# A change to a kernel

A Trainium2 kernel in raw Bass. Each change is traced through the code before it is run; then its result is given, and at the end why.

## The inputs

From the reference program:

~~~python
D_MODEL = 2048
BATCH = 1
SEQ = 256
DEPTH = 1
CHUNK = 64
HEAD_DIM = 128
SWA_Q_HEADS = 8
SWA_KV_HEADS = 2
WINDOW = 128
WINDOW_CHUNKS = WINDOW // CHUNK
SB_HEADS = 8
SB_BLOCK = 128
DN_HEADS = 8
DN_CONV = 4
SWA_Q_W = SWA_Q_HEADS * HEAD_DIM
SWA_KV_W = SWA_KV_HEADS * HEAD_DIM
SB_W = SB_HEADS * HEAD_DIM
DN_W = DN_HEADS * HEAD_DIM
IN_WIDTHS = (SWA_Q_W, SWA_KV_W, SWA_KV_W,
             SB_W, SB_W, SB_W,
             3 * DN_W, DN_HEADS, DN_HEADS, DN_W,
             D_MODEL, D_MODEL, D_MODEL)
N_IN = sum(IN_WIDTHS)
N_GROUPS = 4
EXPERTS_PER_GROUP = 8
N_EXPERTS = N_GROUPS * EXPERTS_PER_GROUP
TOP_K = 2
D_EXPERT = 512
MOE_BLOCK = 128
PLE_DIM = 256
kernel_name = "hybrid_swa_stickbreak_gdn_hiermoe"
~~~

The reference program's inputs, by name, type and shape:

~~~text
x: float32 [1, 256, 2048]
p: float32 [1, 1, 256, 256]
mix_norm: float32 [1, 2048]
w_in: float32 [1, 2048, 14864]
swa_q_norm: float32 [1, 128]
swa_k_norm: float32 [1, 128]
swa_sinks: float32 [1, 8]
sb_q_norm: float32 [1, 128]
sb_k_norm: float32 [1, 128]
dn_conv: float32 [1, 4, 3072]
dn_a_log: float32 [1, 8]
dn_dt_bias: float32 [1, 8]
dn_out_norm: float32 [1, 128]
w_branch_a: float32 [1, 1024, 2048]
w_branch_b: float32 [1, 1024, 2048]
w_branch_c: float32 [1, 1024, 2048]
w_out: float32 [1, 2048, 2048]
ffn_norm: float32 [1, 2048]
w_group: float32 [1, 2048, 4]
b_group: float32 [1, 4]
w_router: float32 [1, 2048, 32]
b_router: float32 [1, 32]
w_e_gate: float32 [1, 32, 2048, 512]
w_e_up: float32 [1, 32, 2048, 512]
w_e_down: float32 [1, 32, 512, 2048]
ple_norm: float32 [1, 2048]
w_ple_gate: float32 [1, 2048, 2048]
w_ple_proj: float32 [1, 256, 2048]
~~~

## The kernel

This version passes the check below. Parts that the changes do not touch are left out, as marked.

~~~python
import concourse.bass as bass
from concourse import mybir
# ... lines 3 to 9 stand in the diff
ds = bass.ds
P = 128
D = 2048
KT = D // P
S = 256
TT = S // P
CH = 64
NCH = S // CH
NH = 8
SWQ, SWK, SWV = 0, 1024, 1280
SBQ, SBK, SBV = 1536, 2560, 3584
DNQ, DNK, DNV, DNAB, DNZ = 4608, 5632, 6656, 7680, 7696
GATE = 8720
N_IN = GATE + 3 * D
# ... lines 24 to 30 stand in the diff
BIG = 1e30
F_NGC, F_BETA, F_BEG, F_KD, F_SINK, F_CONV = 0, 2, 4, 6, 8, 9
NF = 21
SMALL, LATE = 11, 9
EXP_LN_SET = 6
PAIRS, PRO = 4, 4
# ... lines 37 to 41 left out
def out_units(n):
    return range(NG_U + 4 * n, NG_U + 4 * n + 4)
# ... lines 44 to 49 left out
def hybrid_trunk(nc, x, p, mix_norm, w_in, swa_q_norm, swa_k_norm, swa_sinks, sb_q_norm, sb_k_norm, dn_conv,
                 dn_a_log, dn_dt_bias, dn_out_norm, w_branch_a, w_branch_b, w_branch_c, w_out, ffn_norm, w_group,
                 b_group, w_router, b_router, w_e_gate, w_e_up, w_e_down, ple_norm, w_ple_gate, w_ple_proj, out):
    ctx = ExitStack()
    with ctx:
        def sb(name, shape, dt=F32):
# ... lines 56 to 65 stand in the diff
            base[f"ufull{b}"] = (f"full{b}", 16 * (1 + 2 * NH))
        base["u_hi"], base["u_lo"] = ("w_hi", PRO + 8 * NH), ("v_lo", 4 * NH + 2)
        for b in PL_PIECE:
            base[f"plfull{b}"] = (f"mfull{b}", 16 * (NE // 2 if b < 2 else NE))
        def sem(name):
            name = base.get(name, (name, 0))[0]
            if name not in sems:
                sems[name] = ctx.enter_context(nc.semaphore(name))
            return sems[name]
        def event(name, n):
            name, before = base.get(name, (name, 0))
            return sem(name), n + before
# ... lines 78 to 80 left out
        x_tok = sb("x_tok", [P, TT, D])
        xnT_at = -(-nc.sbuf_base // 32) * 32
        xnT = sb("xnT", [P, KT, S])
        mo_at = -(-nc.sbuf_base // 32) * 32
        mo = sb("mo", [P, 10240])
# ... lines 86 to 90 left out
        slot = [ring[:, 2048 * s:2048 * s + 2048].rearrange("p (t n) -> p t n", t=KT) for s in range(8)]
        arenas = [[ring, 16384, 24576], [mo, 0, 4096]]
        places = {}
# ... lines 94 to 107 left out
        pT = tmp(384)
# ... lines 109 to 115 left out
        abw, abT = r_dn.rearrange("p (t n) -> p t n", t=KT), r_sw
        v_sb = v_sb.rearrange("p (t n) -> p t n", t=TT)
        vt_sw = vt_sw.rearrange("p (g n) -> p g n", g=2)
        raw_sb = sb("raw_sb", [P, 2, S])
        raw_dn = sb("raw_dn", [P, 3, 3 + S])
        kT_sw = sb("kT_sw", [P, 2, S])
# ... lines 122 to 128 left out
        rb = sb("rb", [P, 64])
        gains = sb("gains", [P, 8])
        ng, ngf, ngp, ngr = (sb(n, [P, KT]) for n in ("ng", "ngf", "ngp", "ngr"))
        rs2 = sb("rs2", [P, 8])
# ... lines 133 to 135 left out
        ident, ones, nones, negL, upper = (sb(n, [P, P]) for n in ("ident", "ones", "nones", "negL", "upper"))
        scan_masks = sb("scan_masks", [P, 4 * P])
        capdn, nmask, cumc, sufc = (scan_masks[:, P * i:P * i + P] for i in range(4))
        pin = scan_masks[:].rearrange("p (j n) -> p j n", j=2)
        capsb, masksw = sb("capsb", [P, 3, P]), sb("masksw", [P, 3, P])
# ... lines 141 to 158 stand in the diff
        lT = raw_sb[0:NG + NE, 1, :]
        tail = mo[:, 8704:10240]
        selw = tail[:, 1408:1472].rearrange("p (t s) -> p t s", t=TT)
        xw = tail[:, 0:512].rearrange("p (t s) -> p t s", t=KT)
        sw = tail[:, 512:768].rearrange("p (t s) -> p t s", t=TT)
# ... lines 164 to 167 left out
        h_tok = hp[:, :].rearrange("p (t k c) -> p t k c", t=TT, k=KT)
# ... lines 169 to 182 left out
        uh, ul = ([w[:].rearrange("p t n -> p (t n)").rearrange("p (k n) -> p k n", k=4) for w in ws] for ws in (wh, wl))
        oh = nc.alloc_sbuf_tensor_at("oh", [P, 3, NH, S], F32R, offset=ring_at + 4 * 16384)
        ol = nc.alloc_sbuf_tensor_at("ol", [P, 3, NH, S], F32R, offset=mo_at + 4 * 4096)
        mh = nc.alloc_sbuf_tensor_at("mh", [P, KT, S], F32R, offset=mo_at)
        ml = nc.alloc_sbuf_tensor_at("ml", [P, KT, S], F32R, offset=hp_at)
# ... lines 188 to 200 left out
        bank = [ctx.enter_context(nc.psum_tensor(f"bank{i}", [P, 512], F32)) for i in range(8)]
# ... lines 202 to 222 left out
        def _(sp):
# ... lines 224 to 258 left out
            def unit_load(u):
# ... lines 260 to 266 left out
                else:
                    for i in range(12):
                        n, b = i // 3, i % 3
                        if u in gate_units(i):
                            k = 4 * (u - gate_units(i)[0])
                            of = w_in_v[:, k:k + 4, GATE + b * D + 512 * n:GATE + b * D + 512 * n + 512]
                        if u in branch_units(i):
                            k = 4 * (u - branch_units(i)[0])
                            of = w_br_v[b][:, k:k + 4, 512 * n:512 * n + 512]
# ... lines 276 to 311 left out
            def later_pieces(h, odd, skip_up=False):
                e = 2 * h + odd
                first = isinstance(h, int) and h == 0
                if not first:
                    before = blocks_before(e - 1)
                    for i in range(3):
                        if skip_up and i == 2:
                            continue
                        sp.wait_ge(*event(f"mused{i}", before))
                        expert_piece(i, e, odd).then_inc(sem(f"mfull{i + 6 * odd}"), 16)
                before = blocks_before(e)
                if first:
                    sp.wait_ge(*event("mused2", before))
                    expert_piece(2, e + 1).then_inc(sem("mfull2"), 16)
                for i in range(3, 6):
                    sp.wait_ge(*event(f"mused{i}" if i < 5 else "y_mm", before))
# ... lines 328 to 334 left out
            before = blocks_before(NE - 1)
            blocks = before + sp.value_load(jobs[0:1, 0, NE - 1:NE], min_val=0, max_val=7) + 1
            for u in range(NPL):
                if u < 4:
                    sp.wait_ge(*event(f"mused{PL_PIECE[u]}", before if u < 2 else blocks))
# ... lines 340 to 343 left out
            for n in range(4):
                for t in range(TT):
                    sp.wait_ge(*event("result", 2 * n + t + 1))
                    sp.dma_start(out_v[:, t, n * 512:n * 512 + 512], x_tok[:, t, n * 512:n * 512 + 512])\
                      .then_inc(sem("stored"), 16)
            sp.wait_ge(*event("stored", 16 * 8))
# ... lines 350 to 356 stand in the diff
            pool.memset(nones[:], -1.0)
            pool.memset(capsb[:], 0.0)
            pool.memset(capdn, 0.0)
            pool.memset(masksw[:], 0.0)
            pool.memset(row_cols, 0.0)
            pool.drain()
            pool.tensor_copy(iota[:], ioi).then_inc(sem("iota"), 1)
            sel_(out=ident[:], in_=ident[:], compare_op=ALU.not_equal, fill=1.0, base=0, pattern=[[-1, P]],
                 channel_multiplier=1).then_inc(sem("ident"), 1)
            sel_(out=negL[:], in_=nones[:], compare_op=ALU.is_ge, fill=0.0, base=0, pattern=[[-1, P]], channel_multiplier=1)
            sel_(out=upper[:], in_=ones[:], compare_op=ALU.is_gt, fill=0.0, base=0, pattern=[[1, P]], channel_multiplier=-1)
            for b in (0, 2):
                sel_(out=capsb[:, b, :], in_=capsb[:, b, :], compare_op=ALU.is_gt, fill=-BIG, base=0,
                     pattern=[[1, P]], channel_multiplier=-1)
# ... lines 371 to 375 left out
            pool.memset(masksw[CH:P, 1, CH:P], -BIG)
            pool.drain()
            pool.memset(masksw[0:CH, 0, CH:P], -BIG)
            pool.memset(masksw[0:CH, 2, CH:P], -BIG)
# ... lines 380 to 387 stand in the diff
                pool.tensor_tensor(xl[:, k:k + 4, 0:P], xnT[:, k:k + 4, 0:P], xh[:, k:k + 4, 0:P], ALU.subtract)\
                    .then_inc(sem("x_lo0"), 1)
# ... lines 390 to 396 left out
            def squares_lo(n):
                pool.wait_ge(*event("dn_sq", n))
                pool.tensor_tensor(dn_lo[:], sq_dn, dn_hi[:], ALU.subtract).then_inc(sem("dn_sq_lo"), 1)
            with pool.Fori(1, NH) as h:
                for s in range(1, 8, 2):
                    lo_pieces(s % PAIRS, 8 * h + s + PRO)
                    if s == 1:
# ... lines 404 to 410 stand in the diff
        @block.tensor
        def _(pe):
            mm = pe.matmul
            pe.wait_ge(*event("ident", 1))
            def transposes(src, ready, evac, base):
                for i in range(8):
# ... lines 417 to 419 left out
                    if i >= 4:
                        pe.wait_ge(*event(evac, base + i - 3))
# ... lines 422 to 425 left out
            def tile(to, p, t, lo, part=0, parts=1, hold=None):
                steps = [(w_, x_, k) for w_, x_ in ((wh[p], xh), (wh[p], xl), (wl[p], xh)) for k in range(KT)]
# ... lines 428 to 430 left out
                for i in range(part * n, part * n + n):
                    w_, x_, k = steps[i]
                    if i == 2 * KT:
                        pe.wait_ge(*event(*lo))
# ... lines 435 to 438 left out
            def key_pass(g, w_, x_, part, ready=()):
                for k in range(KT):
                    if k % 4 == 0:
                        for name, before in ready:
                            pe.wait_ge(*event(name, before + k // 4 + 1))
# ... lines 444 to 458 left out
            mm(bank[2][:], ones[:], sq_sb, start=True, stop=True).then_inc(sem("ksw_ss"), 1)
# ... lines 460 to 462 left out
            mm(bank[6][:, 0:60], ones[0:1, :], rows[0:1, 0:60], start=True, stop=True).then_inc(sem("rows_bc"), 1)
# ... lines 464 to 468 left out
            m.then_inc(sem("abT"), 1)
# ... lines 470 to 472 left out
            m.then_inc(sem("vT"), 1)
            PIECES = ((0, 6), (6, 12), (12, 20), (20, 32))
            def wide(h, q, hold=None):
                s = q // 4
                p, to = s % PAIRS, bank[s % 2]
# ... lines 478 to 494 left out
            def mix(m, n, dense):
# ... lines 496 to 553 left out
                for r in range(6):
# ... lines 555 to 576 left out
                    if r == 1:
# ... lines 578 to 580 left out
                        mm(bank[2][:, S + P:2 * S], v_sb[:, 1, :], am[:, S:3 * P], start=False, stop=True,
                           skip_group_check=True).then_inc(sem("sb_av"), 1)
# ... lines 583 to 618 left out
                mm(bank[5][:, 0:S], ones[:], sq_dn[:, 0:S], start=True, stop=True).then_inc(sem("dn_oss"), 1)
            pe.wait_ge(*event("kT_sw", 1))
            wide(0, 0)
            pe.wait_ge(*event("abT_sb", 1))
            pe.wait_ge(*event("rb", 1))
            for t in range(TT):
                m = mm(bank[6][:, 64 + 16 * t:80 + 16 * t], abT[:, t * P:t * P + P], ab_sel[:], start=True, stop=True)
            m.then_inc(sem("ab_tok"), 1)
# ... lines 627 to 630 left out
            mm(bank[7][:, 16:32], sufc, gt[:, 4, :], start=True, stop=True).then_inc(sem("gc"), 1)
# ... lines 632 to 647 left out
                    pe.wait_ge(*event("Gb", 4))
                    row_products(ex)
# ... lines 650 to 672 stand in the diff
                     lambda k, t: xl[:, k, tok(t)], 4 * j, j == 0, j == 3, a, b, hold)
            def first_gates(q, hold=None):
                if q == 0:
                    pe.wait_ge(*event("raw", 8 * NH))
                if q == FIRST:
                    pe.wait_ge(*event("sb_out", NH))
                i, q0, n = (0, 0, FIRST) if q < FIRST else (1, FIRST, 32 - FIRST)
                at, end = 96 * (q - q0) // n, 96 * (q - q0 + 1) // n
                while at < end:
                    b = min(end, at // 24 * 24 + 24)
                    gate_unit(i, at // 24, at % 24, b - at // 24 * 24, hold if b == end else None)
                    at = b
# ... lines 685 to 710 left out
            for i in range(12):
                if 1 <= i < 11:
                    gate(i + 1)
# ... lines 714 to 721 stand in the diff
                    for j in range(4):
                        m = pe.transpose(bank[4 + t][:, j * P:j * P + P], x_tok[:, t, (4 * n + j) * P:(4 * n + j) * P + P], ident[:])
                    m.then_inc(sem("x1T_in"), 1)
            def part_logits(n):
                pe.wait_ge(*event("x1T", 2 * n + 2))
# ... lines 727 to 731 left out
                if n == 2:
                    m.then_inc(sem("lT_mm"), 1)
                else:
                    m.then_inc(sem("lT_part"), 1)
            for n in range(4):
                pe.wait_ge(*event("gsig", 22 + 2 * n if n < 2 else 24))
                if n >= 2:
                    pe.wait_ge(*event("x1", 2 * n - 2))
# ... lines 740 to 782 stand in the diff
                pe.wait_ge(*event("x2", 2 * v - 1 + t))
# ... lines 784 to 800 stand in the diff
                pe.wait_ge(*event("xw", v))
                for i, b in ((0, 0), (1, 0), (2, 1), (3, 1)):
                    piece, n = (at[i] + 6 * odd, gate_full) if i < 3 else (at[i], full)
                    pe.wait_ge(*event(f"mfull{piece}", n))
                    for k in range(8):
                        for j in range(4):
# ... lines 807 to 809 left out
                            if i == 2 and k == 0 and j == 0:
                                m.then_inc(sem(f"mused{at[1]}"), 1)
# ... lines 812 to 816 left out
                    else:
                        m.then_inc(sem(f"mused{at[i]}"), 1)
                pe.wait_ge(*event("sw", v))
                for t in range(TT):
                    m = pe.transpose(bank[2][:, t * P:t * P + P], sw[:, t, :], ident[:])
                    if t == 0:
                        m.then_inc(sem(f"mused{at[3]}"), 1)
                m.then_inc(sem("swT_mm"), 1)
                pe.wait_ge(*event("swT", v))
                pe.wait_ge(*event("hidden", v + 1))
                pe.transpose(bank[2][:, S:S + P], hh, ident[:]).then_inc(sem("hT_mm"), 1)
                pe.wait_ge(*event("hidT", v))
                for i in range(2):
                    pe.wait_ge(*event(f"mfull{4 + i}", full))
# ... lines 831 to 834 left out
                                   m_down[i][:, 0, a, j * 512:j * 512 + 512], start=(c == 0), stop=(c == 3))
                    if i == 1:
# ... lines 837 to 842 stand in the diff
                first = isinstance(h, int) and e == 0
                w0 = 0 if first else pe.value_load(jobs[0:1, 1, ds(e, 1)], min_val=0, max_val=64)
                more = pe.value_load(jobs[0:1, 0, ds(e, 1)], min_val=0, max_val=7)
                with pe.Fori(0, more + 1) as w:
                    window(w0 + w + 1, gate_full, full, odd, first)
            def ple_part(n):
                for t in range(TT):
                    for j in range(2):
# ... lines 851 to 860 stand in the diff
            with pe.Fori(2, 6) as h:
                for odd in range(2):
                    expert(h, odd)
                ple_part(h - 2)
            with pe.Fori(6, NE // 2) as h:
# ... lines 866 to 872 stand in the diff
                    pe.wait_ge(*event("x3_lo", i - 5))
                mm(bank[CHUNK_BANK[i]][:], swT[32 * j:32 * j + 32, t, :], ysb[32 * j:32 * j + 32, :], start=True, stop=True)\
# ... lines 875 to 882 left out
            def ple_mm(u, t, product, ks=range(8), first=False, last=False):
                x_, w_ = ((x3h, plh[u % 2]), (x3l, plh[u % 2]), (x3h, pll[u % 4]))[product]
# ... lines 885 to 888 left out
            pe.wait_ge(*event("y", w0 + more + 2))
            pe.wait_ge(*event("x2", 2 * (w0 + more) + 3))
# ... lines 891 to 896 left out
            for q in range(4):
                u, ks = q // 2, range(4 * (q % 2), 4 * (q % 2) + 4)
# ... lines 899 to 930 left out
        def bc(ap, shape):
            return ap.to_broadcast(shape)
        @block.scalar
        def _(act):
            def f(out, in_, func, **kw):
                return act.activation(out, in_, func, **kw)
# ... lines 937 to 1125 left out
            def o_hi(b):
                f(oh[:, b, :, :], outs[:, b, :, :], ACT.Copy).then_inc(sem("o_hi"), 1)
            mix(NH, lambda s: o_hi(s - 4) if s in (4, 5) else None, unit_hi, lambda: sig(0))
            unit_hi(10)
            act.wait_ge(*event("head", NH + 1))
# ... lines 1131 to 1142 left out
            act.wait_ge(*event("lT_mm", 1))
            f(lT, bank[6][0:NG + NE, 0:S], ACT.Copy).then_inc(sem("lT"), 1)
            x1_squares(3)
            for t in range(TT):
                f(sm[:, 8 + 4 * t:12 + 4 * t], sm[:, 4 * t:4 * t + 4], ACT.Copy, accum_out=rs2[:, t:t + 1])
# ... lines 1148 to 1155 stand in the diff
            for t in range(TT):
                f(lg[:, t, 0:NG], lg[:, t, 0:NG], ACT.Exp, bias=rsm[:, 6, t:t + 1], accum_out=rsm[:, 9, t:t + 1])
            act.drain().then_inc(sem("gexps"), 1)
            def window(v):
                act.wait_ge(*event("gate_mm", v))
                f(eg, bank[0][:, 0:P], ACT.Sigmoid).then_inc(sem("gate_sig"), 1)
                act.wait_ge(*event("swT_mm", v))
                f(swT, bank[2][:, 0:S].rearrange("p (t n) -> p t n", t=TT), ACT.Copy).then_inc(sem("swT"), 1)
                act.wait_ge(*event("hT_mm", v))
                f(hT, bank[2][:, S:S + P], ACT.Copy).then_inc(sem("hidT"), 1)
                act.wait_ge(*event("y_mm", v))
                f(ysb, bank[3][:], ACT.Copy).then_inc(sem("y"), 1)
            act.wait_ge(*event("jobs", 1))
            with act.Fori(0, NE) as e:
                more = act.value_load(jobs[0:1, 0, ds(e, 1)], min_val=0, max_val=7)
                w0 = act.value_load(jobs[0:1, 1, ds(e, 1)], min_val=0, max_val=64)
# ... lines 1172 to 1220 left out
        def _(dve):
            tt, ts, stt = dve.tensor_tensor, dve.tensor_scalar, dve.scalar_tensor_tensor
            def nxt():
                dve.drain()
            dve.memset(epsb[:], EPS).then_inc(sem("eps"), 1)
# ... lines 1226 to 1237 left out
            ts(x_n[:, 0, :], x_tok[:, 0, :], rs2[:, 4:5], None, ALU.mult).then_inc(sem("x_n0"), 1)
# ... lines 1239 to 1244 left out
                   bc(ng[:, k:k + 4].unsqueeze(2), [P, 4, P]), ALU.mult).then_inc(sem("xnT"), 1)
            dve.wait_ge(*event("full0", 16))
            dve.tensor_copy(wh[0][:], slot[0]).then_inc(sem("w_hi0"), 1)
# ... lines 1248 to 1262 left out
            dve.tensor_copy(rb[:, 0:60], bank[6][:, 0:60]).then_inc(sem("rb"), 1)
# ... lines 1264 to 1267 left out
                .then_inc(sem("kT_sw"), 1)
# ... lines 1269 to 1272 left out
            tt(g_(0), ab_psum[:, :, 0:8], bc(rb[:, 0:8].unsqueeze(1), [P, TT, 8]), ALU.add).then_inc(sem("ab_v"), 1)
# ... lines 1274 to 1280 left out
            dve.tensor_copy(gt[:, 6:8, :].rearrange("p i n -> p (i n)"), bank[7][:, 0:32]).then_inc(sem("gc_sb"), 1)
# ... lines 1282 to 1360 left out
                tt(spd, spd, bc(upper[:].unsqueeze(1), [P, 2, P]), ALU.mult).then_inc(sem("sb_sp"), 1)
# ... lines 1362 to 1453 left out
            def unit_lo(u):
                dve.wait_ge(*event("u_hi", u + 1))
                tt(ul[u % PAIRS], unit_slot[u % PAIRS], uh[u % PAIRS], ALU.subtract).then_inc(sem("u_lo"), 1)
            def o_lo(b):
                dve.wait_ge(*event("o_hi", b + 1))
                tt(ol[:, b, :, :], outs[:, b, :, :], oh[:, b, :, :], ALU.subtract).then_inc(sem("o_lo"), 1)
            mix(NH, lambda j: None, lambda: o_lo(0), lambda s: (unit_lo(s), o_lo(1) if s == 8 else None), lambda s: None)
            def prod(i):
                b = i % 3
                dve.wait_ge(*event("gsig", 2 * i + 2))
                dve.wait_ge(*event("unit_mm", branch_units(i)[1] + 1))
# ... lines 1465 to 1469 left out
                for t in range(TT):
                    if b:
                        tt(macc[t], macc[t], esig[t], ALU.add).then_inc(sem("merging"), 1)
                    else:
                        dve.engine_nop().then_inc(sem("merging"), 1)
            def merged_lo(n):
                for t in range(TT):
# ... lines 1477 to 1490 stand in the diff
                    if n == 3:
                        dve.wait_ge(*event("lT_part", 2))
                    tt(x1T[n % 2][:, :, t * P:t * P + P], bank[4 + t][:].rearrange("p (k n) -> p k n", k=4),
                       bc(ngr[:, 4 * n:4 * n + 4].unsqueeze(2), [P, 4, P]), ALU.mult).then_inc(sem("x1T"), 1)
            unit_lo(10)
            o_lo(2)
            for u in range(11, NU):
# ... lines 1498 to 1503 left out
                if u in (79, 83, 87):
                    x1_add((u - 79) // 4)
                if u in (81, 85):
# ... lines 1507 to 1574 stand in the diff
            tt(R(10), R(10), R(9), ALU.mult)
            nxt()
            dve.reciprocal(R(11), R(10))
# ... lines 1578 to 1597 stand in the diff
                for t in range(TT):
                    dve.tensor_copy(pple[:, t, ds(n * 512, 512)], bank[t][:])
            def add(v, t):
                dve.wait_ge(*event("c_mm", 2 * v - 1 + t))
                for j in range(4):
# ... lines 1603 to 1614 stand in the diff
                    .then_inc(sem("xw"), 1)
                add(v, 0)
# ... lines 1617 to 1643 stand in the diff
                expert(2 * h)
                expert(2 * h + 1)
                projected(h - 2)
            with dve.Fori(12, NE) as e:
                expert(e)
            def chunk_add(i):
# ... lines 1650 to 1652 left out
                tt(o, o, bank[CHUNK_BANK[i]][:], ALU.add).then_inc(sem("x2_last"), 1)
            def chunk_lo(i):
                t, j = i // 4, i % 4
                hi = x3h[:, 4 * j:4 * j + 4, t * P:t * P + P]
                dve.wait_ge(*event("x3_hi", CHUNK_ORDER.index(i) + 1))
                tt(x3l[:, 4 * j:4 * j + 4, t * P:t * P + P], bank[CHUNK_BANK[i]][:].rearrange("p (k n) -> p k n", k=4), hi,
                   ALU.subtract).then_inc(sem("x3_lo"), 1)
# ... lines 1660 to 1706 left out
~~~

## The check

Each version is built for the chip and then run in the instruction-level simulator with its race detector on. The run must end, and the outputs must be finite and agree with the reference within bounds. A version can fail by a data race, a semaphore race, a deadlock, NaN or inf, wrong values, a read of memory that it has not written, or a refusal by the build. The simulator fills memory that was never written with NaN and refuses most reads of bytes that still belong to an earlier tile.

## Change 1, to the kernel above

~~~diff
--- before.py
+++ after.py
@@ -3,7 +3,7 @@
 from contextlib import ExitStack
 F32 = mybir.dt.float32
 F32R = mybir.dt.float32r
-I32 = mybir.dt.int32
+I32, U32 = mybir.dt.int32, mybir.dt.uint32
 ALU = mybir.AluOpType
 ACT = mybir.ActivationFunctionType
 AX = mybir.AxisListType
@@ -24,7 +24,6 @@
 NE, NG, EPG = 32, 4, 8
 DE = 512
 WIN = 32
-NSLOT = 2 * S
 PLE = 256
 HS = P ** -0.5
 EPS = 1e-6
@@ -56,10 +55,10 @@
             return ctx.enter_context(nc.sbuf_tensor(name, shape, dt))
         sems = {}
         base = {name: (group, i) for group, names in (
-            ("pool_step", ("ab_zero", "iota", "ident", "consts")),
-            ("pe_step", ("ksw_ss", "rows_bc", "abT", "vT", "ab_tok", "gc", "lT_mm", "logits", "pT_mm", "counts", "places", "slots")),
+            ("pool_step", ("ab_zero", "iota", "ident", "consts", "upto", "h_tok1")),
+            ("pe_step", ("ksw_ss", "rows_bc", "abT", "vT", "ab_tok", "gc", "lT_mm", "last_t0", "logits", "pT_mm", "places", "counts")),
             ("act_step", ("x_squares0", "x_rms0", "x_squares1", "x_rms", "x_n1", "ksw_sq", "ksw_rt", "v_raw", "abT_sb", "vt_sw", "ab_sp", "gc_exp", "x1_rms", "gexps")),
-            ("dve_step", ("eps", "x_bias0", "x_n0", "x_bias1", "w_hi0", "rb", "kT_sw", "ab_v", "g", "gc_sb", "maxes", "chosen", "pT", "windows",
+            ("dve_step", ("eps", "x_bias0", "x_n0", "x_bias1", "w_hi0", "rb", "kT_sw", "ab_v", "g", "gc_sb", "maxes", "chosen", "pT",
                           "jobs"))) for i, name in enumerate(names)}
         base.update(x3T_in=("xnT_in", 8), late_in=("x_in0", 16), x_in=("x_half0", 16), wpp_in=("x_half1", 16))
         for b in range(PAIRS):
@@ -141,18 +140,16 @@
         ones_r = sb("ones_r", [P, P], F32R)
         dn_hi, dn_lo = (nc.alloc_sbuf_tensor_at(name, [P, 512], F32R, offset=places[of])
                         for name, of in (("dn_hi", "r_dn"), ("dn_lo", "sq_dn")))
-        iota = sb("iota", [P, NSLOT + WIN])
-        ioi = xnT[:, :, :].rearrange("p t s -> p (t s)")[:, 0:NSLOT + WIN].bitcast(I32)
+        iota = sb("iota", [P, S + WIN + 1])
+        ioi = xnT[:, :, :].rearrange("p t s -> p (t s)")[:, 0:S + WIN + 1].bitcast(I32)
         wr = sb("wr", [P, KT, NG + NE])
         lg = sb("lg", [P, TT, NG + NE])
-        desc = sb("desc", [P, NG + NE])
-        rt = raw_dn[:, :, :].rearrange("p a b -> p (a b)")[:, 0:768].rearrange("p (i t e) -> p i t e", i=12, t=TT)
+        desc = sb("desc", [P, NG])
+        rt = [m[:].rearrange("p b n -> p (b n)")[:, 64 * i:64 * i + 64].rearrange("p (t e) -> p t e", t=TT)
+              for m in (capsb, masksw) for i in range(6)]
         rsm = sb("rsm", [P, 16, TT])
-        thr = sb("thr", [NE, 8])
-        cntb, nwb = raw_sb[0:NE, 0, 0:P], raw_sb[0:NE, 0, P:S]
-        cmp8 = sb("cmp8", [NE, 8])
         posw = sb("posw", [P, 4, NE])
-        jobs = sb("jobs", [1, 3, NE], I32)
+        jobs = sb("jobs", [1, 3, NE + 1], I32)
         pw = sb("pw", [P, 4])
         xg = mo[:, 8192:8704]
         x1T = [mo[:, 8192 + 1024 * i:9216 + 1024 * i].rearrange("p (k s) -> p k s", k=4) for i in range(2)]
@@ -350,7 +347,7 @@
         @block.gpsimd
         def _(pool):
             sel_ = pool.affine_select
-            pool.iota(ioi, pattern=[[1, NSLOT + WIN]], base=0, channel_multiplier=0)
+            pool.iota(ioi, pattern=[[1, S + WIN + 1]], base=0, channel_multiplier=0)
             pool.memset(r_dn, 0.0).then_inc(sem("ab_zero"), 1)
             pool.memset(ident[:], 0.0)
             pool.memset(ones[:], 1.0)
@@ -380,8 +377,6 @@
             pool.drain()
             pool.memset(masksw[:, 1, 0:CH], -BIG)
             pool.tensor_scalar(desc[:, 0:NG], iota[:, 0:NG], -1.0, float(NG), ALU.mult, ALU.add)
-            pool.tensor_scalar(desc[:, NG:NG + NE], iota[:, 0:NE], -1.0, float(NE), ALU.mult, ALU.add)
-            pool.tensor_scalar(thr[:], iota[0:NE, 0:8], float(WIN), float(WIN), ALU.mult, ALU.add)
             pool.drain().then_inc(sem("consts"), 1)
             for k in range(0, KT, 4):
                 pool.wait_ge(*event("x_hi", k // 4 + 1))
@@ -404,7 +399,12 @@
                         squares_lo(h)
             lo_pieces(1, 8 * NH + 1 + PRO)
             squares_lo(NH)
-            pool.wait_ge(*event("jobs", 1))
+            pool.wait_ge(*event("sb_sp", NH))
+            pool.tensor_tensor(upper[:], upper[:], ident[:], ALU.add).then_inc(sem("upto"), 1)
+            pool.wait_ge(*event("x1_rms", 1))
+            pool.tensor_scalar(h_tok[:, 1, 4:KT, :], x_tok[:, 1, :].rearrange("p (c k) -> p k c", k=KT)[:, 4:KT, :],
+                               rs2[:, 5:6], 1.0, ALU.mult, ALU.mult).then_inc(sem("h_tok1"), 1)
+            pool.wait_ge(*event("chosen", 1))
             pool.memset(swT, 0.0)
             pool.memset(ysb, 0.0)
             pool.drain().then_inc(sem("y"), 1)
@@ -650,23 +650,26 @@
             pe.wait_ge(*event("ones_r", 1))
             with pe.Fori(1, NH) as h:
                 mix(h - 1, h, lambda q, hold=None: wide(h, q, hold))
-            def unit(u, to, hi, lo, k0, first, last, a=0, b=24, hold=None):
+            BY_PRODUCT = [(i, t, k) for i in range(3) for t in range(TT) for k in range(4)]
+            BY_TOKENS = [(i, t, k) for t in range(TT) for i in range(3) for k in range(4)]
+            def unit(u, to, hi, lo, k0, first, last, a=0, b=24, hold=None, steps=BY_PRODUCT):
                 p = u % PAIRS
-                steps = [(x_, w_, t, k) for x_, w_ in ((hi, uh), (lo, uh), (hi, ul)) for t in range(TT) for k in range(4)]
                 if a == 0:
                     pe.wait_ge(*event("u_hi", u + 1))
                 for j in range(a, b):
-                    x_, w_, t, k = steps[j]
-                    if j == 16 and u == 1:
+                    i, t, k = steps[j]
+                    x_, w_ = ((hi, uh), (lo, uh), (hi, ul))[i]
+                    if (i, t, k) == (2, 0, 0) and u == 1:
                         pe.wait_ge(*event("w_lo", 4 * NH + 2))
-                    elif j == 16:
+                    elif (i, t, k) == (2, 0, 0):
                         pe.wait_ge(*event("u_lo", u + 1 if u else 2))
                     if hold and j == b - 1:
                         hold()
-                    m = mm(to[t][:], x_(k0 + k, t), w_[p][:, k, :], start=(first and j < 8 and k == 0),
-                           stop=(last and j >= 16 and k == 3))
+                    m = mm(to[t][:], x_(k0 + k, t), w_[p][:, k, :], start=(first and i == 0 and k == 0),
+                           stop=(last and i == 2 and k == 3))
                 if b == 24:
                     m.then_inc(sem("unit_mm"), 1)
+                return m
             tok = lambda t: slice(t * P, t * P + P)
             def gate_unit(i, j, a=0, b=24, hold=None):
                 unit(gate_units(i)[j], bank[2 * (i % 2):2 * (i % 2) + 2], lambda k, t: xh[:, k, tok(t)],
@@ -714,8 +717,8 @@
                 if i in (3, 6, 9):
                     merged_transposes(i // 3 - 1)
                 branch(i)
-            def x1_transposes(n):
-                for t in range(TT):
+            def x1_transposes(n, tiles=range(TT)):
+                for t in tiles:
                     pe.wait_ge(*event("x1", 2 * n + t + 1))
                     if n:
                         pe.wait_ge(*event("x1T", 2 * n - 1 + t))
@@ -740,43 +743,51 @@
                 for j in range(4):
                     if n == 0:
                         pe.wait_ge(*event("mT_lo", 2 * j + 2))
-                    unit(out_units(n)[j], bank[2 * (n % 2):2 * (n % 2) + 2], lambda k, t: mh[:, k, tok(t)],
-                         lambda k, t: ml[:, k, tok(t)], 4 * j, j == 0, j == 3)
+                    of = (out_units(n)[j], bank[2 * (n % 2):2 * (n % 2) + 2], lambda k, t: mh[:, k, tok(t)],
+                          lambda k, t: ml[:, k, tok(t)], 4 * j, j == 0, j == 3)
+                    if n == 3 and j == 3:
+                        unit(*of, 0, 12, steps=BY_TOKENS).then_inc(sem("last_t0"), 1)
+                        unit(*of, 12, 18, steps=BY_TOKENS)
+                        x1_transposes(3, (0,))
+                        unit(*of, 18, 24, steps=BY_TOKENS)
+                    else:
+                        unit(*of)
                     if n == 0 and j == 0:
                         merged_transposes(3)
                     if n and j == 1:
                         x1_transposes(n - 1)
                     if n and j == 2:
                         part_logits(n - 1)
-            x1_transposes(3)
+            def first_logits(t):
+                mm(bank[7][:, t * 36:t * 36 + 36], lT[:, t * P:t * P + P], ident[0:NG + NE, 0:NG + NE], start=True, stop=False)
+            def last_logits(t, ks):
+                for k in ks:
+                    m = mm(bank[7][:, t * 36:t * 36 + 36], x1T[1][:, k, t * P:t * P + P], wr[:, 12 + k, :], start=False,
+                           stop=(k == 3))
+                return m
             pe.wait_ge(*event("lT", 1))
-            for t in range(TT):
-                pe.wait_ge(*event("x1T", 7 + t))
-                logits = bank[7][:, t * 36:t * 36 + 36]
-                mm(logits, lT[:, t * P:t * P + P], ident[0:NG + NE, 0:NG + NE], start=True, stop=False)
-                for k in range(4):
-                    m = mm(logits, x1T[1][:, k, t * P:t * P + P], wr[:, 12 + k, :], start=False, stop=(k == 3))
-            m.then_inc(sem("logits"), 1)
+            first_logits(0)
+            pe.wait_ge(*event("x1T", 7))
+            last_logits(0, range(2))
+            x1_transposes(3, (1,))
+            last_logits(0, range(2, 4))
+            first_logits(1)
+            pe.wait_ge(*event("x1T", 8))
+            last_logits(1, range(4)).then_inc(sem("logits"), 1)
             pe.wait_ge(*event("p_in", 32))
             for j in range(2):
                 for t in range(TT):
                     m = pe.transpose(bank[0][:, (2 * j + t) * P:(2 * j + t) * P + P], pin[:, t, j * P:j * P + P], ident[:])
             m.then_inc(sem("pT_mm"), 1)
             pe.wait_ge(*event("chosen", 1))
-            O = rt[:, 6]
-            mm(bank[6][0:NE, 128:256], O[:, 0, :], ones[:], start=True, stop=False)
-            mm(bank[6][0:NE, 128:256], O[:, 1, :], ones[:], start=False, stop=True).then_inc(sem("counts"), 1)
+            O = rt[6]
+            pe.wait_ge(*event("upto", 1))
             mm(bank[7][:, 0:32], upper[:], O[:, 0, :], start=True, stop=False, skip_group_check=True)
             mm(bank[7][:, 32:64], upper[:], O[:, 1, :], start=False, stop=False, skip_group_check=True)
-            mm(bank[7][:, 32:64], ones[:], O[:, 0, :], start=False, stop=False, skip_group_check=True)
-            pe.wait_ge(*event("windows", 1))
-            for t in range(TT):
-                m = mm(bank[7][:, t * 32:t * 32 + 32], cntb, upper[0:NE, 0:NE], start=False, stop=(t == 1),
-                       skip_group_check=True)
-            m.then_inc(sem("places"), 1)
-            mm(bank[2][:, 0:32], cntb, upper[0:NE, 0:NE], start=True, stop=True)
-            mm(bank[2][:, 32:64], nwb, upper[0:NE, 0:NE], start=True, stop=True)
-            mm(bank[2][:, 64:96], nwb, ident[0:NE, 0:NE], start=True, stop=True).then_inc(sem("slots"), 1)
+            mm(bank[7][:, 32:64], ones[:], O[:, 0, :], start=False, stop=True, skip_group_check=True)\
+                .then_inc(sem("places"), 1)
+            mm(bank[6][:, 128:160], ones[:], O[:, 0, :], start=True, stop=False)
+            mm(bank[6][:, 128:160], ones[:], O[:, 1, :], start=False, stop=True).then_inc(sem("counts"), 1)
             def combine(v, t):
                 if t == 0:
                     pe.wait_ge(*event("y", v))
@@ -784,17 +795,20 @@
                 for j in range(4):
                     m = mm(bank[4 + j][:], swT[32 * j:32 * j + 32, t, :], ysb[32 * j:32 * j + 32, :], start=True, stop=True)
                 return m
-            def window(v, gate_full, full, odd, first=False):
-                at = (2, 3, 0, 1) if first else (0, 1, 2, 3)
-                pe.wait_ge(*event("selw", v))
+            def gather(v, n):
+                pe.wait_ge(*event("selw", n))
                 pe.wait_ge(*event("hidden", v))
                 for t in range(TT):
                     for j in range(4):
                         m = mm(bank[0][32 * j:32 * j + 32, :], selw[:, t, :], h_rows[:, t, 512 * j:512 * j + 512],
                                start=(t == 0), stop=(t == 1))
                 m.then_inc(sem("xg_mm"), 1)
+            def window(v, gate_full, full, odd, first=False):
+                at = (2, 3, 0, 1) if first else (0, 1, 2, 3)
+                if not first:
+                    gather(v, v + 1)
                 combine(v, 0).then_inc(sem("c_mm"), 1)
-                pe.wait_ge(*event("xg", v))
+                pe.wait_ge(*event("xg", v if first else v + 1))
                 for q in range(4):
                     m = pe.transpose(bank[1][:, q * P:q * P + P], xg[:, q * P:q * P + P], ident[:])
                 m.then_inc(sem("xw_mm"), 1)
@@ -837,6 +851,8 @@
                         m.then_inc(sem("y_mm"), 1)
                     else:
                         m.then_inc(sem("mused4"), 1)
+                if first:
+                    gather(v + 1, v + 1)
             def expert(h, odd):
                 e = 2 * h + odd
                 gate_full, full = (h + 1) * 16, (e + 1) * 16
@@ -851,10 +867,12 @@
                         m = mm(bank[t][:], kT_sw[:, j, t * P:t * P + P], wpp[:, j, ds(n * 512, 512)],
                                start=(j == 0), stop=(j == 1))
                 m.then_inc(sem("pple_mm"), 1)
+            pe.wait_ge(*event("h_tok", 2))
+            pe.wait_ge(*event("h_tok1", 1))
+            gather(1, 1)
             pe.wait_ge(*event("jobs", 1))
-            pe.wait_ge(*event("h_tok", 2))
+            expert(0, 0)
             pe.wait_ge(*event("wpp_in", 16))
-            expert(0, 0)
             expert(0, 1)
             expert(1, 0)
             expert(1, 1)
@@ -866,7 +884,7 @@
                 for odd in range(2):
                     expert(h, odd)
             more = pe.value_load(jobs[0:1, 0, NE - 1:NE], min_val=0, max_val=7)
-            w0 = pe.value_load(jobs[0:1, 1, NE - 1:NE], min_val=0, max_val=64)
+            w0 = pe.value_load(jobs[0:1, 1, NE - 1:NE], min_val=1, max_val=64)
             def last_rows(i):
                 t, j = i // 4, i % 4
                 if i >= 6:
@@ -1148,8 +1166,8 @@
             act.drain()
             inverse_root(rs2[:, 4:6], rs2[:, 0:2], 1.0 / D).then_inc(sem("x1_rms"), 1)
             act.drain()
-            for t in range(TT):
-                f(h_tok[:, t, :, :], x_tok[:, t, :].rearrange("p (c k) -> p k c", k=KT), ACT.Copy,
+            for t, k in ((0, KT), (1, 4)):
+                f(h_tok[:, t, 0:k, :], x_tok[:, t, :].rearrange("p (c k) -> p k c", k=KT)[:, 0:k, :], ACT.Copy,
                   scale=rs2[:, 4 + t:5 + t]).then_inc(sem("h_tok"), 1)
             act.wait_ge(*event("maxes", 1))
             f(rsm[:, 8, :], rsm[:, 7, :], ACT.Exp)
@@ -1477,14 +1495,17 @@
                     dve.wait_ge(*event("mT_hi", 2 * n + t + 1))
                     tt(ml[:, 4 * n:4 * n + 4, t * P:t * P + P], bank[6 + t][:].rearrange("p (k n) -> p k n", k=4),
                        mh[:, 4 * n:4 * n + 4, t * P:t * P + P], ALU.subtract).then_inc(sem("mT_lo"), 1)
-            def x1_add(n):
-                dve.wait_ge(*event("unit_mm", out_units(n)[3] + 1))
+            def x1_add(n, tiles=range(TT)):
+                if tiles == (0,):
+                    dve.wait_ge(*event("last_t0", 1))
+                else:
+                    dve.wait_ge(*event("unit_mm", out_units(n)[3] + 1))
                 dve.wait_ge(*event("x_in", 16))
-                for t in range(TT):
+                for t in tiles:
                     o = x_tok[:, t, n * 512:n * 512 + 512]
                     tt(o, o, bank[2 * (n % 2) + t][:], ALU.add).then_inc(sem("x1"), 1)
-            def x1_evac(n):
-                for t in range(TT):
+            def x1_evac(n, tiles=range(TT)):
+                for t in tiles:
                     dve.wait_ge(*event("x1T_in", 2 * n + t + 1))
                     if n == 2:
                         dve.wait_ge(*event("lT_part", 1))
@@ -1507,68 +1528,66 @@
                     x1_evac((u - 81) // 4)
                 unit_lo(u)
             x1_evac(2)
-            x1_add(3)
-            x1_evac(3)
+            for t in range(TT):
+                x1_add(3, (t,))
+                x1_evac(3, (t,))
+            dve.memset(jobs[0:1, 1, 0:1], 0)
             dve.wait_ge(*event("logits", 1))
             R = lambda i: rsm[:, i, :]
-            b8 = lambda i, w: bc(rsm[:, i, :].unsqueeze(2), [P, TT, w])
+            of_tile = lambda i, t: rsm[:, i, t:t + 1]
             dve.wait_ge(*event("x1_rms", 1))
             for t in range(TT):
                 stt(lg[:, t, :], bank[7][:, 36 * t:36 * t + 36], rs2[:, 4 + t:5 + t], rb[:, 24:60], ALU.mult, ALU.add)
             nxt()
-            g4 = rt[:, 0, :, 0:NG]
+            g4 = rt[0][:, :, 0:NG]
             dve.tensor_reduce(R(0), lg[:, :, 0:NG], AX.X, ALU.max)
             nxt()
-            tt(g4, lg[:, :, 0:NG], b8(0, NG), ALU.is_equal)
+            for t in range(TT):
+                stt(g4[:, t, :], lg[:, t, 0:NG], of_tile(0, t), desc[:], ALU.is_equal, ALU.mult)
             ts(R(6), R(0), -1.0, None, ALU.mult)
             nxt()
-            tt(g4, g4, bc(desc[:, 0:NG].unsqueeze(1), [P, TT, NG]), ALU.mult)
-            nxt()
             dve.tensor_reduce(R(1), g4, AX.X, ALU.max)
             nxt()
-            tt(g4, bc(desc[:, 0:NG].unsqueeze(1), [P, TT, NG]), b8(1, NG), ALU.is_equal)
-            nxt()
-            gm = rt[:, 1, :, 0:NG]
-            ts(gm, g4, 1.0, BIG, ALU.subtract, ALU.mult)
-            nxt()
-            el = rt[:, 2]
             for t in range(TT):
-                e4 = el[:, t, :].rearrange("p (g e) -> p g e", g=NG)
-                tt(e4, lg[:, t, NG:].rearrange("p (g e) -> p g e", g=NG), bc(g4[:, t, :].unsqueeze(2), [P, NG, EPG]), ALU.mult)
-            nxt()
+                ts(g4[:, t, :], desc[:], of_tile(1, t), 2 * BIG, ALU.is_equal, ALU.mult)
+            nxt()
+            el, oh1, oh2, O = rt[2], rt[3], rt[4], rt[6]
+            top, at = rt[5][:, :, 0:8], rt[9][:, :, 0:8].bitcast(U32)
             for t in range(TT):
-                e4 = el[:, t, :].rearrange("p (g e) -> p g e", g=NG)
-                tt(e4, e4, bc(gm[:, t, :].unsqueeze(2), [P, NG, EPG]), ALU.add)
-            nxt()
-            def first_max(m, first, one_hot, scratch):
-                dve.tensor_reduce(R(m), el, AX.X, ALU.max)
-                nxt()
-                tt(scratch, el, b8(m, NE), ALU.is_equal)
-                nxt()
-                tt(scratch, scratch, bc(desc[:, NG:].unsqueeze(1), [P, TT, NE]), ALU.mult)
-                nxt()
-                dve.tensor_reduce(R(first), scratch, AX.X, ALU.max)
-                nxt()
-                tt(one_hot, bc(desc[:, NG:].unsqueeze(1), [P, TT, NE]), b8(first, NE), ALU.is_equal)
-                nxt()
-            oh1, oh2 = rt[:, 3], rt[:, 4]
-            first_max(2, 3, oh1, rt[:, 5])
-            stt(el, oh1, -3e38, el, ALU.mult, ALU.add)
-            nxt()
-            first_max(4, 5, oh2, rt[:, 5])
-            tt(R(7), R(4), R(2), ALU.subtract).then_inc(sem("maxes"), 1)
-            O = rt[:, 6]
+                stt(el[:, t, :].rearrange("p (g e) -> p g e", g=NG), bc(g4[:, t, :].unsqueeze(2), [P, NG, EPG]), BIG,
+                    lg[:, t, NG:].rearrange("p (g e) -> p g e", g=NG), ALU.subtract, ALU.min)
+            nxt()
+            for t in range(TT):
+                dve.max(top[:, t, :], el[:, t, :])
+            nxt()
+            for t in range(TT):
+                dve.max_index(at[:, t, :], top[:, t, :], el[:, t, :])
+            tt(R(7), top[:, :, 1], top[:, :, 0], ALU.subtract).then_inc(sem("maxes"), 1)
+            nxt()
+            for j, one_hot in enumerate((oh1, oh2)):
+                tt(one_hot, bc(iota[:, 0:NE].unsqueeze(1), [P, TT, NE]), bc(at[:, :, j:j + 1], [P, TT, NE]), ALU.is_equal)
+            nxt()
             tt(O, oh1, oh2, ALU.add).then_inc(sem("chosen"), 1)
             dve.wait_ge(*event("pT_mm", 1))
             dve.tensor_copy(kT_sw[:].rearrange("p j s -> p (j s)"), bank[0][:]).then_inc(sem("pT"), 1)
+            dve.wait_ge(*event("places", 1))
+            tt(posw[:, 0:2, :], bank[7][:, 0:64].rearrange("p (t e) -> p t e", t=TT), O, ALU.mult).then_inc(sem("hidden"), 1)
+            nxt()
+            of_first = lambda i: posw[:, i, 0:1]
+            of_expert = lambda i: pw[:, i:i + 1]
+            def rows_of(c, of):
+                for t in range(TT):
+                    i = ts(selw[:, t, :], iota[:, ds(c + 1, WIN)], of(t), None, ALU.is_equal)
+                i.then_inc(sem("selw"), 1)
+            rows_of(0, of_first)
             dve.wait_ge(*event("counts", 1))
-            dve.tensor_copy(cntb, bank[6][0:NE, 128:256])
-            nxt()
-            tt(cmp8[:], bc(cntb[:, 0:1], [NE, 8]), thr[:], ALU.is_gt)
-            nxt()
-            dve.tensor_reduce(thr[:, 0:1], cmp8[:], AX.X, ALU.add)
-            nxt()
-            ts(nwb, bc(thr[:, 0:1], [NE, P]), 1.0, None, ALU.add).then_inc(sem("windows"), 1)
+            ts(jobs[0:1, 2, 0:NE], bank[6][0:1, 128:160], 1.0, 0.0, ALU.subtract, ALU.max)
+            nxt()
+            ts(jobs[0:1, 0, 0:NE], jobs[0:1, 2, 0:NE], 5, None, ALU.logical_shift_right)
+            nxt()
+            dve.tensor_tensor_scan(jobs[0:1, 1, 1:NE + 1], jobs[0:1, 0, 0:NE], ones[0:1, 0:NE], 0.0, ALU.add, ALU.add)\
+                .then_inc(sem("jobs"), 1)
+            dve.engine_nop().then_inc(sem("x2"), 1)
             dve.wait_ge(*event("gexps", 1))
             ts(R(10), R(8), 1.0, None, ALU.add)
             nxt()
@@ -1578,20 +1597,10 @@
             nxt()
             tt(R(12), R(11), R(8), ALU.mult)
             nxt()
-            tt(rt[:, 7], oh1, b8(11, NE), ALU.mult)
-            tt(rt[:, 8], oh2, b8(12, NE), ALU.mult)
-            nxt()
-            tt(posw[:, 2:4, :], rt[:, 7], rt[:, 8], ALU.add)
-            dve.wait_ge(*event("places", 1))
-            pos = bank[7][:, 0:64].rearrange("p (t e) -> p t e", t=TT)
-            stt(rt[:, 9], pos, 1.0, O, ALU.add, ALU.mult)
-            nxt()
-            ts(posw[:, 0:2, :], rt[:, 9], 1.0, None, ALU.subtract).then_inc(sem("hidden"), 1)
-            dve.wait_ge(*event("slots", 1))
-            dve.tensor_copy(jobs[0:1, 2, :], bank[2][0:1, 0:32])
-            dve.tensor_copy(jobs[0:1, 1, :], bank[2][0:1, 32:64])
-            ts(jobs[0:1, 0, :], bank[2][0:1, 64:96], 1.0, None, ALU.subtract).then_inc(sem("jobs"), 1)
-            dve.engine_nop().then_inc(sem("x2"), 1)
+            for j, one_hot in enumerate((oh1, oh2)):
+                tt(rt[7 + j], one_hot, bc(rsm[:, 11 + j, :].unsqueeze(2), [P, TT, NE]), ALU.mult)
+            nxt()
+            tt(posw[:, 2:4, :], rt[7], rt[8], ALU.add)
             nxt()
             def projected(n):
                 dve.wait_ge(*event("pple_mm", n + 1))
@@ -1603,12 +1612,10 @@
                     o = x_tok[:, t, j * 512:j * 512 + 512]
                     i = tt(o, o, bank[4 + j][:], ALU.add)
                 i.then_inc(sem("x2"), 1)
-            def window(v, c):
-                for t in range(TT):
-                    i = ts(selw[:, t, :], iota[:, ds(c, WIN)], pw[:, t:t + 1], None, ALU.is_equal)
-                i.then_inc(sem("selw"), 1)
-                dve.wait_ge(*event("xg_mm", v))
+            def gathered(n):
+                dve.wait_ge(*event("xg_mm", n))
                 dve.tensor_copy(xg, bank[0][:]).then_inc(sem("xg"), 1)
+            def window(v, c, of):
                 dve.wait_ge(*event("xw_mm", v))
                 tt(xw.rearrange("p (j q) s -> p q j s", j=4), bank[1][:].rearrange("p (q j s) -> p q j s", q=4, j=4),
                    bc(ngf[:].rearrange("p (j q) -> p q j", j=4).unsqueeze(3), [P, 4, 4, WIN]), ALU.mult)\
@@ -1617,27 +1624,32 @@
                 dve.wait_ge(*event("gate_sig", v))
                 tt(eg, eg, bank[0][:, 0:P], ALU.mult)
                 for t in range(TT):
-                    i = ts(sw[:, t, :].rearrange("p (j s) -> p j s", j=4), bc(iota[:, ds(c, WIN)].unsqueeze(1), [P, 4, WIN]),
-                           pw[:, t:t + 1], pw[:, 2 + t:3 + t], ALU.is_equal, ALU.mult)
+                    i = ts(sw[:, t, :].rearrange("p (j s) -> p j s", j=4), bc(iota[:, ds(c + 1, WIN)].unsqueeze(1), [P, 4, WIN]),
+                           of(t), of(2 + t), ALU.is_equal, ALU.mult)
                 i.then_inc(sem("sw"), 1)
                 nxt()
                 dve.wait_ge(*event("up_mm", v))
                 tt(hh, eg, bank[1][:, 0:P], ALU.mult).then_inc(sem("hidden"), 1)
                 add(v, 1)
+            def start_of(w):
+                return nc.s_assert_within(w * WIN, 0, S - WIN, skip_runtime_bounds_check_because=
+                                          "a window starts before its expert's last row")
             def expert(e):
-                if not isinstance(e, int):
-                    w0 = dve.value_load(jobs[0:1, 1, ds(e, 1)], min_val=0, max_val=64)
-                    c0 = dve.value_load(jobs[0:1, 2, ds(e, 1)], min_val=0, max_val=NSLOT)
-                else:
-                    w0 = c0 = 0
+                w0 = dve.value_load(jobs[0:1, 1, ds(e, 1)], min_val=1, max_val=64)
                 more = dve.value_load(jobs[0:1, 0, ds(e, 1)], min_val=0, max_val=7)
                 dve.tensor_copy(pw[:], posw[:, :, ds(e, 1)].rearrange("p a e -> p (a e)"))
                 nxt()
                 with dve.Fori(0, more + 1) as w:
-                    c = nc.s_assert_within(c0 + w * WIN, 0, NSLOT, skip_runtime_bounds_check_because=
-                                           "a window starts before its expert's last slot")
-                    window(w0 + w + 1, c)
-            expert(0)
+                    c = start_of(w)
+                    rows_of(c, of_expert)
+                    gathered(w0 + w + 2)
+                    window(w0 + w + 1, c, of_expert)
+            gathered(1)
+            with dve.Fori(0, dve.value_load(jobs[0:1, 0, 0:1], min_val=0, max_val=7) + 1) as w:
+                c = start_of(w)
+                window(w + 1, c, of_first)
+                rows_of(c + WIN, of_first)
+                gathered(w + 2)
             with dve.Fori(1, 4) as e:
                 expert(e)
             with dve.Fori(2, 6) as h:
~~~

### Trace

1. Hunks in order.
- Adds `U32`; drops `NSLOT`.
- Step semaphores: `pool_step` gains `upto`, `h_tok1`. `pe_step` gains `last_t0`, loses `slots`, and swaps `places` and `counts`. `dve_step` loses `windows`.
- `iota` and `ioi` become S+WIN+1 = 289 wide. `desc` is 4 wide. `rt` moves from `raw_dn` into `capsb` and `masksw`. `thr`, `cmp8`, `cntb`, `nwb` go. `jobs` is [1,3,33].
- Pool: adds `ident` to `upper`, writes part of `h_tok` tile 1, and clears `swT` and `ysb` after `chosen` instead of `jobs`.
- PE: `unit` takes a step order; the last out unit is split by token tile; logits are split; counts and places are reshaped (banks 6, 7); `gather` is separated and expert 0 prefetches.
- ACT: `h_tok` tile 1 only k 0..3.
- DVE: per-tile `x1_add`/`x1_evac`, new top-2 by `max`/`max_index`, `jobs` by shift and scan, 1-based places, new window loops.

2. Step semaphores. Do increments occur in list order? PE: `lT_mm` in `part_logits(2)` at n=3, j=2; `last_t0` at j=3; then `logits`, `pT_mm`, `places`, `counts`. DVE: `maxes`, `chosen`, `pT`, `jobs`. Pool: `consts`, `upto`, `h_tok1`. All match.

3. Split unit. `BY_TOKENS` 0..11 are t=0, i=0..2, k=0..3; (2,0,0) sits at j=8 and takes the `u_lo` wait; steps 12..23 are t=1, and only b=24 increments `unit_mm`. `BY_PRODUCT` has (2,0,0) at j=16, as before. Bank 2 is complete at `last_t0`; DVE then reads bank 2 while PE writes bank 3. No bank is shared.

4. Is there a cycle at the tail? DVE finishes `x1_evac(2)` (x1T=6), waits `last_t0`, adds t0 (x1=7). PE, after steps 12..17, waits x1 7 and x1T 5, transposes into bank 4 (x1T_in 7), and finishes 18..23. DVE evacuates t0 (x1T 7), then waits `unit_mm` and adds t1 (x1 8). PE waits `lT`, which ACT makes after `lT_mm`, then x1T 7, then x1 8, and transposes into bank 5. DVE gives x1T 8. `(t,) == (0,)` picks the right branch and `range(TT)` does not. It progresses.

5. Logits in bank 7: tile 0's group starts and stops before `first_logits(1)` sets start, so the cleared bits harm no open group. Places: `start=True` on 0:32 clears the bank's bits, the first write to 32:64 overwrites, and the `ones` product adds. This is the idiom the Trainium skill's PSUM page allows. Bank 6 columns 128:160 held the lT sums, read by ACT before `lT`, which PE waited for.

6. `upper` plus `ident`. Who still reads `upper`? The printed DVE reader is the `sb_sp` product, and Pool waits `sb_sp` NH; PE waits `upto`. Any reader in omitted lines cannot be checked. The sum is 1 for column >= row, so places are 1-based inclusive and unchosen rows give 0 after multiplying by `O`.

7. Pool's `h_tok` piece. It reads `x_tok` tile 1 and `rs2[:,5:6]` after `x1_rms`, which follows ACT's squares and the x1 adds. The hp bytes also hold `ml`, last read by the out units; x1 8 follows `unit_mm`, so they are free. Pieces 0:4 and 4:16 are disjoint and cover KT. PE waits `h_tok` 2 and `h_tok1`. Later DVE adds to `x_tok` follow `xg_mm`, hence follow the Pool read. Operands are all SBUF, legal for Pool.

8. Earlier clears of `swT` and `ysb`. `chosen` follows `logits`, so PE has finished with x1T[1] and lT. The address lines are left out; areas inside `tail` are safe by that order.

9. Router. `rt[0..5]` fill capsb's 384 columns, `rt[6..11]` masksw's. Readers of the masks are unprinted. g4 = (lg==max)*desc; after the reduce, g4 = 2e30 for the chosen group. `(g4 - 1e30) min lg` gives lg in the group and -1e30 outside. The eight real experts fill the top eight, so the -1e30 ties never reach indices 0 and 1. A `nxt()` stands between `max` and `max_index`, and again before the one-hots. `at` is 4-byte uint32 compared with fp32 iota, small integers, exact. ACT's in-place Exp on `lg` waits `maxes`, after DVE's reads.

10. Jobs. Count 0: max(-1,0)=0, shift 0, one window. Count 33: 32>>5 = 1, two windows. Count 256: 7. The scan gives (more + state) + 1 into entries 1..32, so w0 of expert 1 is more0+1 and `min_val=1` holds. Entry 0 is zero by the memset, which ACT needs at e=0. int32 in and out suits the raw shift. Whether the builder restricts an int32 scan the Trainium skill does not say; its prohibition on int32 concerns accumulator reads, not this output.

11. Window indices. `ds(c+1, 32)` matches places c+1..c+32. Largest: c=224, `rows_of(c+WIN)` reads 257..288, and the width is 289. In bounds exactly. An empty prefetch gives zeros from written `h_rows`.

12. Counts for m windows in expert 0. DVE: selw 1, gathered(1). PE: `gather(1,1)`, window 1 waits xg 1, at the end `gather(2,2)` waits selw 2 and hidden 2, both made by DVE after window 1. After m: selw = xg_mm = xg = m+1. Expert 1, v=m+1: PE waits selw m+2; DVE's `rows_of` makes it, then `gathered(w0+w+2)` waits m+2; PE waits xg v+1 = m+2. A middle expert keeps the same offset, and so does expert 31.

13. Buffer reuse. selw is rewritten only after `gathered` saw xg_mm. xg is rewritten after `xw_mm`. Bank 0: the prefetch waits hidden v+1, after DVE read the gate columns; gate matmuls wait xg. At the expert 0 exit the next gather waits a selw issued behind DVE's copy. Bank 1 has its hidden v wait moved to the previous gather, which still precedes. Banks 4..7: `combine(1,0)` waits x2 1, whose nop now sits behind the bank 6 and bank 7 reads and drains.

14. Other moved work. selw's first write overlaps x1T[1], but `logits` was waited for. xg overlaps x1T[0], read earlier. posw[:,2:4] is written before the first window's `sw`, with `nxt()` between. `wpp_in` is still waited for before any `ple_part`.

15. Weighing: no fault follows from printed lines. The riskiest new access is the expert 0 prefetch of selw and bank 0, closed by `gather(v + 1, v + 1)` waiting selw and hidden v+1. Residual risk lies in omitted readers of `upper`, aliases of `ysb`, and the builder's view of the int32 scan. The forecast is a pass.

Verdict before the run: it passes the check (chance of passing: 77 in 100).

### Result

The version passed the check. It also gave the right result on a Trainium2 chip.

## Why change 1 passed

A near version failed with a data race:

~~~text
RaceCondition: Single-core race (core 0)
WRITE(mo) without proper synchronization with prior op READ(mo) which is PE instruction #5413, but this WRITE is only synchronized with PE instructions through #5391.
Prior Instruction I-4637 :  PE Matmult out=[dt.float32@bank0_set+32768:[[512, 32], [1, 512]]] in=[dt.float32@hp_set+1024:[[4096, 128], [1, 512]], dt.float32@mo_set+10112:[[10240, 128], [1, 32]]] start_tensor_calc=True stop_tensor_calc=False tile_size=(128, 32) tile_position=(0, 64) 
[cut]
~~~

From that version to this one:

~~~diff
--- before.py
+++ after.py
@@ -809,5 +809,5 @@
                     gather(v, v + 1)
                 combine(v, 0).then_inc(sem("c_mm"), 1)
-                pe.wait_ge(*event("xg", v))
+                pe.wait_ge(*event("xg", v if first else v + 1))
                 for q in range(4):
                     m = pe.transpose(bank[1][:, q * P:q * P + P], xg[:, q * P:q * P + P], ident[:])
@@ -1613,7 +1613,8 @@
                     i = tt(o, o, bank[4 + j][:], ALU.add)
                 i.then_inc(sem("x2"), 1)
-            def window(v, n, c, of):
+            def gathered(n):
                 dve.wait_ge(*event("xg_mm", n))
                 dve.tensor_copy(xg, bank[0][:]).then_inc(sem("xg"), 1)
+            def window(v, c, of):
                 dve.wait_ge(*event("xw_mm", v))
                 tt(xw.rearrange("p (j q) s -> p q j s", j=4), bank[1][:].rearrange("p (q j s) -> p q j s", q=4, j=4),
@@ -1642,9 +1643,12 @@
                     c = start_of(w)
                     rows_of(c, of_expert)
-                    window(w0 + w + 1, w0 + w + 2, c, of_expert)
+                    gathered(w0 + w + 2)
+                    window(w0 + w + 1, c, of_expert)
+            gathered(1)
             with dve.Fori(0, dve.value_load(jobs[0:1, 0, 0:1], min_val=0, max_val=7) + 1) as w:
                 c = start_of(w)
-                window(w + 1, w + 1, c, of_first)
+                window(w + 1, c, of_first)
                 rows_of(c + WIN, of_first)
+                gathered(w + 2)
             with dve.Fori(1, 4) as e:
                 expert(e)
~~~

The weak place is the exit of expert 0. Its last trip runs `rows_of(c + WIN, of_first)`, and PE's `gather(v + 1, v + 1)` reads that `selw`. Expert 1 then starts with `rows_of(c, of_expert)`, which overwrites the same bytes. With m windows in expert 0, `gathered(w + 2)` makes DVE wait for `xg_mm` m+1 first, so every read of the old `selw` has completed.

The near version had no such wait after `rows_of(c + WIN, of_first)`: its wait sat at the head of `window`, as `window(w + 1, w + 1, c, of_first)`, and covered only `xg_mm` m. The message fits. The read at `mo_set+10112` is `selw` with t=0 (8704 + 1408), 32 columns; `hp_set+1024` and tile position (0, 64) give j=2. It is therefore a `gather` matmul. The message does not name the write; likely it is expert 1's first `ts(selw[:, t, :], ...)`.

Moving the copy into `gathered` puts `xg` one count ahead, at m+1, so PE waits `v if first else v + 1`. The deciding rule, that another engine's rewrite must be ordered after the last reader's completion, here by the wait for `xg_mm` m+1, comes from the message and from the skill's statement that the engines synchronize only through semaphores.

The trace in hindsight. The forecast was right. Step 13 decided it: "selw is rewritten only after `gathered` saw xg_mm", with the counts of step 12 (m+1 at the exit). Step 12 is false in "both made by DVE after window 1": `selw` 2 is, but `hidden` 2 is incremented inside `window(1, ...)`, before `add(v, 1)`. Step 15 closed the prefetch by PE's wait on `selw`, which guards the read, not the later overwrite; step 13 held the line that matters. The pass settles the builder's view of the int32 scan. Steps 6 and 8 rested on left-out readers and addresses; no race was reported there.

To carry over. When a gather is prefetched one trip ahead, check at the loop's exit that the next writer of its selector waits for the prefetch's own completion count, not for that of the trip before.
